# A change to a kernel

A Trainium2 kernel in Tile. Each change is traced through the code before it is run; then its result is given, and at the end why.

## The inputs

From the reference program:

~~~python
D_MODEL = 1024
BATCH = 1
SEQ = 256
DEPTH = 1
SSM_WIDTH = D_MODEL // 2
SSM_GROUP = 16
SSM_GROUPS = SSM_WIDTH // SSM_GROUP
SSM_STATE = 64
NSA_HEADS = 8
NSA_KV_GROUPS = 2
HEADS_PER_GROUP = NSA_HEADS // NSA_KV_GROUPS
HEAD_DIM = 64
NSA_WIDTH = NSA_HEADS * HEAD_DIM
CMP_STRIDE = 16
CMP_BLOCK = 2 * CMP_STRIDE
CMP_HIDDEN = 2 * HEAD_DIM
SEL_BLOCK = 64
SEL_TOP_K = 16
WINDOW = 512
Q_BLOCK = 128
D_FF = 4 * D_MODEL
N_MIXERS = 2
KV_WIDTH = 3 * 2 * NSA_KV_GROUPS * HEAD_DIM
IN_WIDTH = SSM_WIDTH + NSA_WIDTH + KV_WIDTH + 3 * NSA_HEADS + N_MIXERS * D_MODEL
EPS = 1e-6
NEG_INF = -1e30
FORCE_BONUS = 1e4
DEPTH_2 = 2
N_RET_LAYERS = (DEPTH_2 + 1) // 2
N_MLA_LAYERS = DEPTH_2 // 2
MIX_WIDTH = D_MODEL
MEM_LEN = 256
MEM_HEADS = 4
MEM_HEAD_DIM = 64
MEM_WIDTH = MEM_HEADS * MEM_HEAD_DIM
TOK_WIDTH = MIX_WIDTH - MEM_WIDTH
RET_HEADS = 6
RET_DK = 128
RET_DV = TOK_WIDTH // RET_HEADS
RET_CHUNK = 128
RET_IN = 4 * TOK_WIDTH + MEM_WIDTH
MLA_HEADS = 6
MLA_NOPE = 64
def setup_inputs(seed=0):
    out = dict(first_inputs(seed))
    for name, value in second_inputs(seed + 1).items():
        if name != "x":
            out[name + "_2"] = value
    return out
def setup_inputs(seed=0):
    import zlib
    import numpy as np
    out = dict(_drawn_inputs(seed))
    spreads = {}
    factors = {'norm1_g': 4.948,
     'ssm_a_re': 200.0,
     'ssm_b_re': 3.183,
     'ssm_b_im': 3.204,
     'ssm_c_re': 3.229,
     'ssm_c_im': 3.231,
     'ssm_b_glu': 26.531,
     'cmp_pe_k': 8.0,
     'q_norm_g': 8.0,
     'k_norm_g': 8.0,
     'mem_norm_2': 64.0,
     'ret_head_norm_2': 200.0,
     'mla_q_norm_2': 62.401,
     'mla_kv_norm_2': 52.096,
     'cmp_pe_v': 3.073,
     'norm2_g': 3.197,
     'norm_gains_2': 5.163,
     'ret_log_decay_2': 2.906}
    for name, (base, spread) in spreads.items():
        noise = np.random.default_rng([zlib.crc32(name.encode()), seed]).standard_normal(out[name].shape)
        drawn = base * np.exp(spread * noise) if base else spread * noise
        out[name] = __import__('jax').numpy.asarray(drawn.astype(out[name].dtype))
    for name, factor in factors.items():
        out[name] = (out[name] * factor).astype(out[name].dtype)
    return out
~~~

## The kernel

This version passes the check below. Parts that the changes do not touch are left out, as marked.

~~~python
from contextlib import ExitStack, nullcontext
import numpy as np
import concourse.bass as bass
import concourse.tile as tile
from concourse import mybir
from concourse.masks import make_identity
F32 = mybir.dt.float32
F32R = mybir.dt.float32r
I32 = mybir.dt.int32
AF = mybir.ActivationFunctionType
ALU = mybir.AluOpType
PSUM = bass.MemoryType.PSUM
P = 128
# ... lines 14 to 18 left out
def _matrices():
    m = {}
    o1, o2, o3, o4 = 512, 1024, 1792, 1816
# ... lines 22 to 51 left out
MATS = _matrices()
def _unit_table():
    t, off = {}, 0
    for name, (_, _, K, N, uk, un) in MATS.items():
        nk = K // P
# ... lines 57 to 61 left out
UNITS, WTOTAL = _unit_table()
def _weights(inputs):
    parts = []
    for name, (src, pick, K, N, uk, un) in MATS.items():
# ... lines 66 to 72 left out
def _layout(inputs):
# ... lines 74 to 82 left out
    st = lambda x: np.ascontiguousarray(x[0].reshape(16, P).T)
# ... lines 84 to 98 left out
    for n, k in enumerate(("ssm_c_re", "ssm_c_im")):
# ... lines 100 to 107 left out
    pe = lambda x: x[0].reshape(16, P).T
# ... lines 109 to 112 left out
    a["pos"] = np.ascontiguousarray(f["positions_2"].reshape(2, P).T)
# ... lines 114 to 118 left out
def _constants():
# ... lines 120 to 124 left out
    c["btab"] = np.ascontiguousarray(bt.astype(np.float32))
# ... lines 126 to 133 left out
    c["vld"] = np.ascontiguousarray((t >= 31).astype(np.float32).reshape(2, P).T)
    r = np.arange(P)
    mk = ((r[:, None] // 16) == np.arange(8)[None, :]).astype(np.float32)
    c["vmask"] = np.ascontiguousarray(mk)
    d = np.arange(384, dtype=np.float32)[None, :] - P - t[:P, None]
    c["rl"] = np.ascontiguousarray(np.stack([np.maximum(d, 0), np.maximum(-d, 0)], axis=1))
    inv = [1.0 / (10000.0 ** (np.arange(0, n, 2, dtype=np.float64) / n)) for n in (128, 32)]
# ... lines 141 to 150 stand in the diff
        self.tc, self.nc, self.i, self.out, self.ctx = tc, tc.nc, ins, out, ctx
        self.dbg = {}
        ec = ctx.enter_context
        self.cp = ec(tc.tile_pool(name="cp", bufs=1))
        self.wp = ec(tc.tile_pool(name="wp", bufs=1))
        self.xp = self.np = None
        self.mrs = [None, None]
        self.un = 0
        self.hp = ec(tc.tile_pool(name="hp", bufs=1))
        self.pp = ec(tc.tile_pool(name="pp", bufs=1, space=PSUM))
        self.have, self.subs, self.copies, self.left = {}, {}, {}, {}
        order = [key for name in ("u", "q", "kvb", "kva", "mg") for key in UNITS if key[0] == name]
        self.ahead = dict(zip(order, order[1:]))
        self.n = 0
    def nm(self, s):
        self.n += 1
        return f"{s}_{self.n}"
    def ps(self, tag, bufs=None):
        b = {"mm": 2, "tr": 2}.get(tag, 1)
        return self.pp.tile([P, 512], F32, tag=tag, name=self.nm(tag), bufs=b)
    def sb(self, pool, shape, tag, dt=F32, bufs=1):
        return pool.tile(list(shape), dt, tag=tag, name=self.nm(tag), bufs=bufs)
# ... lines 173 to 175 left out
    def mm(self, out, l, r, start, stop, **kw):
        self.nc.tensor.matmul(out, l, r, start=start, stop=stop, **kw)
    def tr(self, out, src):
        n = src.shape[0]
        self.nc.tensor.transpose(out, src, self.idn[:n, :n])
    def unit(self, name, n, k):
# ... lines 182 to 185 left out
        if a is not None and a not in self.have and self.have[key][1] == 2:
# ... lines 187 to 192 left out
    def load(self, key, parts=1):
        nc = self.nc
        off, uk, un = UNITS[key]
        w = uk * un
# ... lines 197 to 207 left out
        src = self.i["wts"][off:off + P * w].rearrange("(p n) -> p n", p=P)
# ... lines 209 to 216 left out
    def raw_unit(self, name, n, k):
        off, uk, un = UNITS[name, n, k]
# ... lines 219 to 222 left out
    def mm3(self, out, x, w, start, stop):
        (xh, xl), (wh, wl) = x, w
        self.mm(out, xh, wh, start, False)
        self.mm(out, xh, wl, False, False)
        self.mm(out, xl, wh, False, stop)
    def proj(self, out, name, n, hT, w=None):
        _, _, K, _, uk, un = MATS[name]
        nk = K // P
# ... lines 231 to 236 left out
    def split(self, hi, lo, src):
        self.nc.scalar.copy(hi, src)
        self.nc.vector.tensor_sub(lo, src, hi.bitcast(F32))
    def rsqrt(self, pool, ms, n, tag="rs"):
        rows = ms.shape[0]
# ... lines 242 to 275 left out
        pt = self.ps("tr")
# ... lines 277 to 280 left out
    def norm(self, pool, t, g, spool=None, sq=None):
        nc = self.nc
        hi = self.sb(self.hp, [P, 8, P], f"hTh{t}", F32R)
        lo = self.sb(self.hp, [P, 8, P], f"hTl{t}", F32R)
# ... lines 285 to 292 left out
    def resid(self, pool, t, acc, gain=None, tag=None):
# ... lines 294 to 313 left out
            pt = self.ps("tr")
# ... lines 315 to 324 left out
    def ffn(self, pool, t, hT, rstd, up, down, nch, width):
        nc = self.nc
        acc = [self.ps(f"acc{2 * t}"), self.ps(f"acc{2 * t + 1}")]
        nb = width // P
        total = nch * nb
        prev = None
        for j in range(nch + 1):
            cur = None
            if j < nch:
                pm = self.ps("mm")
# ... lines 335 to 344 left out
                pt = self.ps("tr")
# ... lines 346 to 350 left out
                cur = (hh, hl)
# ... lines 352 to 362 left out
            prev = cur
        return acc
    def mix_out(self, t, hT, name):
        if hT[0].shape[2] > P:
            hT = [x[:, :, t * P:(t + 1) * P] for x in hT]
        acc = [self.ps(f"acc{2 * t}"), self.ps(f"acc{2 * t + 1}")]
# ... lines 369 to 391 left out
        for _ in self.drive_gen(gens, lag):
# ... lines 393 to 401 left out
    def sincos(self, pool, ang, sn, cs, n, after=None):
        nc, v = self.nc, self.nc.vector
        MAGIC = 12582912.0
        two = 2.0 * np.pi
        parts, rest = [], two
        for _ in range(4):
# ... lines 408 to 416 left out
        src = ang
        for c in parts:
            v.scalar_tensor_tensor(m, k, -c, src, op0=ALU.mult, op1=ALU.add)
            src = m
# ... lines 421 to 433 left out
        nc.scalar.activation(a, a, AF.Tanh, scale=GC)
        nc.vector.tensor_scalar(a, a, 0.5, 0.5, op0=ALU.mult, op1=ALU.add)
        nc.vector.tensor_mul(out, a, y)
    def ssm_setup(self, pool, np_):
# ... lines 438 to 440 left out
        def sb(s, tag):
            if list(s) != [P, 16]:
                return self.sb(pool, s, tag)
            used[0] += 1
            return small[:, used[0] - 1, :]
        sp = sb([P, 48], "sp")
        nc.sync.dma_start(sp, self.i["sp"])
        ar, ai, ldt = sp[:, 0:16], sp[:, 16:32], sp[:, 32:48]
        self.sB = sb([P, 4, 2, P], "sB")
# ... lines 450 to 458 left out
        Bt = sb([P, 2, 16, 16], "Bt")
        At = sb([P, 2, 16, 8], "At")
        for T in (Bt, At):
            v.memset(T[:, 0, :, 0:1], 1.0)
            v.memset(T[:, 1, :, 0:1], 0.0)
        sn, cs = sb([P, 16], "sn"), sb([P, 16], "cs")
# ... lines 465 to 472 left out
        def ext(T, n, ec, es):
            bc = lambda e: e.unsqueeze(2).to_broadcast([P, 16, n])
            t1, t2 = self.sb(pool, [P, 16, n], "cstt", bufs=2), self.sb(pool, [P, 16, n], "cstt", bufs=2)
            a, b = T[:, 0, :, 0:n], T[:, 1, :, 0:n]
            v.tensor_mul(t1, a, bc(ec))
            v.tensor_mul(t2, b, bc(es))
            v.tensor_sub(T[:, 0, :, n:2 * n], t1, t2)
            v.tensor_mul(t1, a, bc(es))
            v.tensor_mul(t2, b, bc(ec))
            v.tensor_add(T[:, 1, :, n:2 * n], t1, t2)
        abr, abi, nr = sb([P, 16], "abr"), sb([P, 16], "abi"), sb([P, 16], "nr")
        v.tensor_mul(abr, self.r, cs)
        v.tensor_mul(abi, self.r, sn)
        v.tensor_scalar_add(nr, abr, -1.0)
        self.r2 = sb([P, 16], "r2")
        v.tensor_mul(self.r2, self.r, self.r)
        g = nc.gpsimd
        bc = lambda x: x.unsqueeze(2).to_broadcast([P, 16, 32])
        def mac(e, out, x, y, op, pin=False):
            u1 = self.K0.rearrange("p i (a c) -> p (i a) c", c=32) if e is g else self.sB1[:, 0:2].rearrange("p i n (a c) -> p (i n a) c", c=32)
# ... lines 493 to 497 left out
        self.sB1 = self.sb(pool, [P, 4, 2, P], "sB1")
        self.K0 = sb([P, 4, P], "K0")
        bs = self.sb(np_, [P, 2, 16, 32], "PT", bufs=2)
# ... lines 501 to 507 left out
        v.reciprocal(den, den)
# ... lines 509 to 513 left out
        v.tensor_mul(fi, nr, ai)
        v.tensor_mul(t1, abi, ar)
        v.tensor_sub(fi, fi, t1)
        v.tensor_mul(fi, fi, den)
        nfi = sb([P, 16], "nfi")
# ... lines 519 to 525 stand in the diff
        C0, C1 = ([self.sC[:, m, n] for n in (0, 1)] for m in (0, 1))
        mac(g, C0[0], cr, (fr, fi), 1)
        mac(g, C0[1], cr, (fi, fr), -1)
        yield
        ab = self.sb(np_, [P, 2, 16, 32], "PT", bufs=2)
# ... lines 531 to 535 left out
        sq(e[0], e[1], cs, sn)
        for T, steps in ((Bt, (1, 2, 4, 8)), (At, (1, 2, 4))):
            for n in steps:
                ext(T, n, *e)
                if not (T is At and n == 4):
# ... lines 541 to 543 left out
        self.Bt, self.At = Bt, At
# ... lines 545 to 547 left out
        for n in (0, 1):
            pt = self.ps("tr")
            for i in range(4):
                self.tr(pt[:, i * P:(i + 1) * P], ab[n][:, 4 * i:4 * i + 4, :].rearrange("p j c -> p (j c)"))
            nc.scalar.copy(self.sB1[:, :, n, :], pt.rearrange("p (i s) -> p i s", i=4))
        yield
        g.memset(self.K0, 0.0)
        pt = self.ps("tr")
        for i in range(4):
            for n in (0, 1):
                for jj in range(4):
                    j = 4 * i + jj
                    self.mm(pt[32 * jj:32 * jj + 32, 32 * i:32 * i + 32], bs[n][:, j, :], self.sC[:, 0, n, j, :], n == 0, n == 1, tile_position=(0, 32 * jj))
# ... lines 561 to 568 stand in the diff
        sb = lambda s, tag: self.sb(pool, s, tag)
        pos = sb([P, 2], "pos")
        posi = self.sb(pool, [P, 2], "posi", I32)
        nc.sync.dma_start(posi, self.i["pos"])
        inv = sb([P, 80], "inv")
# ... lines 574 to 576 left out
        for t in (0, 1):
            v.tensor_scalar_mul(ang[:, 80 * t:80 * t + 80], inv, pos[:, t:t + 1])
        self.rsn = self.sb(self.cp, [P, 160], "rsn")
        self.rcs = self.sb(self.cp, [P, 160], "rcs")
# ... lines 581 to 658 stand in the diff
        y = self.sb(pool, [P, 256], "sy")
        u = self.uT[:, i].rearrange("p a t -> p (a t)")
        nc.vector.scalar_tensor_tensor(y, u, self.sdb[:, i:i + 1], yps[:, 0:256], op0=ALU.mult, op1=ALU.add)
        self.gelu(pool, y, [P, 256], "sg", u)
    def ssm_glu(self, pool):
# ... lines 664 to 667 left out
        for i in range(4):
            pm = self.ps("mm")
            for k in range(4):
                self.mm(pm[:, :256], w[:, k, P * i:P * i + P], self.uT[:, k].rearrange("p a t -> p (a t)"), k == 0, k == 3)
            th = self.sb(pool, [P, 256], ("sy", "sga")[i % 2])
            nc.scalar.activation(th, pm[:, :256], AF.Tanh, scale=0.5, bias=hb[:, i:i + 1])
            nc.vector.tensor_scalar(th, th, 0.5, 0.5, op0=ALU.mult, op1=ALU.add)
            nc.vector.tensor_mul(th, th, self.uT[:, i].rearrange("p a t -> p (a t)"))
            nat = lambda x: x[:, i, :].rearrange("p (t a) -> p a t", a=2)
            self.split(nat(self.ysh), nat(self.ysl), th.rearrange("p (a t) -> p a t", a=2))
    def nsa_setup(self, pool):
        nc, v = self.nc, self.nc.vector
        sb = lambda s, tag, b=1: self.sb(pool, s, tag, bufs=b)
        self.ngt = sb([P, 4], "ngt")
# ... lines 682 to 689 stand in the diff
        pe = sb([P, 2, 16], "cpe")
        nc.sync.dma_start(pe, self.i["cpe"])
        for i in (0, 1):
            nc.gpsimd.memset(self.XT[i][:, 256:], 0.0)
            nc.gpsimd.tensor_copy(self.XT[i][:, 256:272], pe[:, i, :])
    def head_norm(self, pool, src, n):
        nc, v = self.nc, self.nc.vector
        sq = self.sb(pool, [P, 2, 256], "ns1", bufs=2).rearrange("p a k -> p (a k)")
        nc.scalar.activation(sq[:, :n * 64], src, AF.Square, scale=0.125)
        ms = self.sb(pool, [P, 8], "nms", bufs=2)
        v.tensor_reduce(ms[:, :n], sq[:, :n * 64].rearrange("p (h d) -> p h d", h=n), axis=mybir.AxisListType.X, op=ALU.add)
        v.tensor_scalar_add(ms[:, :n], ms[:, :n], EPS)
        r = self.rsqrt(pool, ms[:, :n], n, tag="nr")
        s3 = src.rearrange("p (h d) -> p h d", h=n)
        nc.gpsimd.tensor_mul(s3, s3, r.unsqueeze(2).to_broadcast([P, n, 64]))
    def proj_then(self, out, name, n, hT, todo, after=1):
        for k, _ in enumerate(self.proj(out, name, n, hT)):
# ... lines 707 to 711 left out
    def block1_proj(self, sp, pool, t):
# ... lines 713 to 716 left out
        tok = slice(t * P, (t + 1) * P)
        todo = []
        def flip(src, n):
            pt = self.ps("tr")
            for c in range(n):
                self.tr(pt[:, c * P:(c + 1) * P], src[:, c * P:(c + 1) * P])
            return pt
        pm = self.ps("mm")
        yield from self.proj(pm, "u", 0, hT)
        u = self.sb(pool, [P, 512], "q", bufs=2)
        nc.scalar.mul(u, pm, r)
        def u_rest(u=u):
            v.tensor_copy(self.uT[:, :, :, 64 * t:64 * t + 64], flip(u, 4).rearrange("p (c t a) -> p c a t", c=4, a=2))
        todo.append(u_rest)
        pm = self.ps(f"acc{t}")
        yield from self.proj_then(pm, "q", 0, hT, todo, 0)
        q = self.sb(pool, [P, 512], "q", bufs=2)
# ... lines 734 to 740 stand in the diff
        hr = self.sb(pool, [P, 1], "hr", bufs=2)
        v.tensor_scalar_mul(hr, r, 0.5)
        cmpx = self.sb(pool, [P, 512], "q", bufs=2)[:, :256]
        nc.scalar.mul(cmpx, pm[:, :256], r)
        nc.scalar.activation(self.gts[:, t, :], pm[:, 256:280], AF.Tanh, scale=hr)
        v.tensor_scalar(self.gts[:, t, :], self.gts[:, t, :], 0.5, 0.5, op0=ALU.mult, op1=ALU.add)
        def c_rest(cmpx=cmpx):
            pt = flip(cmpx, 2)
            for i in (0, 1):
                src = pt[:, i * P:(i + 1) * P].rearrange("p (a b) -> p b a", b=2)
                for par in (0, 1):
                    for g in (0, 1):
                        o = self.XT[i][64 * par:64 * par + 64, P * g + 64 * t:P * g + 64 * t + 64]
                        s = src[64 * g:64 * g + 64, par, :]
                        (nc.scalar.copy if par else v.tensor_copy)(o, s)
        todo.append(c_rest)
        pm = self.ps(f"acc{2 + t}")
        yield from self.proj_then(pm, "kva", 0, hT, todo, 0)
        k = self.sb(pool, [P, 512], "q", bufs=2)[:, :256]
        nc.scalar.mul(k, pm[:, :256], r)
        nc.scalar.mul(self.V[:, t, :], pm[:, 256:], r)
        self.head_norm(pool, k, 4)
# ... lines 763 to 769 stand in the diff
            pm = self.ps("mm")
            yield from self.proj_then(pm, "mg", n, hT, todo)
            nc.scalar.activation(self.th[t][:, 512 * n:512 * n + 512], pm, AF.Tanh, scale=hr)
    def compress(self, pool):
        nc, v = self.nc, self.nc.vector
        sb = lambda s, tag, b=1: self.sb(pool, s, tag, bufs=b)
        XT, ngt = self.XT, self.ngt
# ... lines 777 to 780 left out
        ph = self.ps("tr")
        for o in range(16):
            for i in (0, 1):
                self.mm(ph[64 * i:64 * i + 48, :P], XT[i][:, o:o + 8 * 47 + 1:8], self.w1[i][:, o, :], o == 0, o == 15, tile_position=(0, 64 * i))
        for i in (0, 1):
            nc.scalar.copy(H[64 * i:64 * i + 48, :], ph[64 * i:64 * i + 48, :P])
        yield
        pt = self.ps("tr")
# ... lines 789 to 793 left out
        v.tensor_add(h0, p3[:, :, :32], cb.to_broadcast([P, 2, 32]))
# ... lines 795 to 797 left out
        hk = sb([P, 2, 16], "hk")
        v.memset(hk, 0.0)
        v.tensor_copy(hk[:, :, :15], hid[0])
        pt = self.ps("tr")
        for g in (0, 1):
            self.mm(pt[:16, 64 * g:64 * g + 64], hk[:, g, :], cw2[:, :64], True, True)
        kc = sb([P, 128], "s8", 2)[:16]
        nc.scalar.copy(kc, pt[:16, :128])
        sq = sb([P, 128], "s8", 2)[:16]
        nc.scalar.activation(sq, kc, AF.Square, scale=0.125)
        ms = sb([16, 2], "kcm")
        v.tensor_reduce(ms, sq.rearrange("p (h d) -> p h d", h=2), axis=mybir.AxisListType.X, op=ALU.add)
        v.tensor_scalar_add(ms, ms, EPS)
        r = self.rsqrt(pool, ms, 2, tag="nr")
        k3 = kc.rearrange("p (h d) -> p h d", h=2)
# ... lines 813 to 823 stand in the diff
        pt = self.ps("tr")
        self.mm(pt[:, :64], hv.rearrange("p a g c -> p (a g c)"), cw2[:, 64:], True, True)
        yield
        vm = sb([P, 8], "vm")
        nc.sync.dma_start(vm, self.i["vmask"])
        self.vblk = sb([P, 8, 64], "vblk")
        v.tensor_mul(self.vblk, pt[:, :64].unsqueeze(1).to_broadcast([P, 8, 64]), vm.unsqueeze(2).to_broadcast([P, 8, 64]))
        bc = sb([P, 256], "btab", 2).rearrange("p (t c) -> p t c", t=2)
        nc.sync.dma_start(bc, self.i["bc"])
        vld = sb([P, 2], "vld")
        nc.sync.dma_start(vld, self.i["vld"])
        self.PcT = sb([P, 256], "PcT")
# ... lines 836 to 842 stand in the diff
            v.tensor_reduce(mx, s, axis=mybir.AxisListType.X, op=ALU.max)
            v.tensor_sub(s, s, mx.unsqueeze(2).to_broadcast([P, 8, 16]))
            nc.scalar.activation(s, s, AF.Exp)
            sm = sb([P, 8], "csm", 2)
            v.tensor_reduce(sm, s, axis=mybir.AxisListType.X, op=ALU.add)
            v.reciprocal(sm, sm)
            gv = self.gts[:, t, 0:8].rearrange("p (g c) -> p c g", g=2)
            v.scalar_tensor_tensor(sm.rearrange("p (c g) -> p c g", g=2), sm.rearrange("p (c g) -> p c g", g=2), vld[:, t:t + 1], gv, op0=ALU.mult, op1=ALU.mult)
            v.tensor_mul(s, s, sm.unsqueeze(2).to_broadcast([P, 8, 16]))
# ... lines 852 to 905 stand in the diff
        for b in (0, 1):
            for g in (0, 1):
                rows = slice(64 * g, 64 * g + 64)
                cols = slice(P * b + 64 * g, P * b + 64 * g + 64)
                self.mm(o[rows, 0:256], self.V[:, 0, cols], PT[g][:, b, 0, :], False, False, tile_position=(0, 64 * g))
            for g in (0, 1):
                rows = slice(64 * g, 64 * g + 64)
                cols = slice(P * b + 64 * g, P * b + 64 * g + 64)
                self.mm(o[rows, P:256], self.V[:, 1, cols], PT[g][:, b, 1, P:], False, b == 1, tile_position=(0, 64 * g))
        self.nc.vector.tensor_copy(self.yn[:, c, :], o[:, :256])
    def mem_prep(self, pool):
        nc, v = self.nc, self.nc.vector
        self.mem = self.new_mix()
        for t in (0, 1):
            mT = self.sb(self.np, [P, 8, P], "memT", bufs=1)
            nc.sync.dma_start(mT, self.i["memT"][t])
            hi, lo = (x[:, :, t * P:(t + 1) * P] for x in self.mem)
            g = self.gain(2)
            for c in range(8):
                self.tc.keep_in_program_order(nc.scalar.mul(hi[:, c, :], mT[:, c, :], g[:, c:c + 1]))
                v.scalar_tensor_tensor(lo[:, c, :], mT[:, c, :], g[:, c:c + 1], hi[:, c, :].bitcast(F32), op0=ALU.mult, op1=ALU.subtract)
                if c % 4 == 3:
                    yield
            if self.mrs[t] is None:
                self.mrs[t] = self.norm_stats(pool, mT, f"mrs{t}", pin=True)
                yield
    def memory(self, pool, l, mkT, mv, tags):
        nc = self.nc
        def one(t):
            pm = self.ps(tags[t])
            yield from self.proj(pm, f"mk{l}", 0, [x[:, :, t * P:(t + 1) * P] for x in self.mem])
            mk = self.sb(pool, [P, 256], "qm", bufs=2)
            nc.scalar.mul(mk, pm[:, :256], self.mrs[t])
            nc.scalar.mul(mv[:, t, :], pm[:, 256:], self.mrs[t])
            pt = self.ps("tr")
# ... lines 941 to 944 left out
    def nsa_chain(self, pool):
        yield from self.compress(pool)
        yield
        yield from self.nsa_heads(pool)
    def order(self, D, st, S, N, sp):
        for k in range(3):
            next(D)
# ... lines 952 to 968 left out
    def block1_mix(self):
        nc, v, tc = self.nc, self.nc.vector, self.tc
        with ExitStack() as es:
# ... lines 972 to 974 left out
            with ExitStack() as es2:
                sp = es2.enter_context(tc.tile_pool(name="b1s", bufs=1))
                np_ = es2.enter_context(tc.tile_pool(name="b1n", bufs=1))
                self.uT = self.sb(sp, [P, 4, 2, P], "uT")
# ... lines 979 to 981 left out
                st = self.ssm_setup(sp, np_)
# ... lines 983 to 987 left out
                S = self.ssm_steps(sp)
# ... lines 989 to 999 left out
            def merge(t):
# ... lines 1001 to 1003 left out
                for n in (0, 1):
# ... lines 1005 to 1007 left out
                        pm = self.ps("mm")
# ... lines 1009 to 1012 left out
                    pt = self.ps("tr")
# ... lines 1014 to 1016 left out
                    lo = ml[:, 4 * n:4 * n + 4, :].rearrange("p c t -> p (c t)")
                    nc.scalar.mul(ho, pt, 0.5)
                    v.scalar_tensor_tensor(lo, pt, 0.5, ho.bitcast(F32), op0=ALU.mult, op1=ALU.subtract)
                acc = yield from self.mix_out(t, (mh, ml), "wo")
# ... lines 1021 to 1025 left out
    def stage1(self, pool, t):
        self.flush(pool, t)
        h, r = self.norm(pool, t, self.gain(1))
        acc = yield from self.ffn(pool, t, h, r, "up", "dn", 8, 512)
        self.resid(pool, t, acc)
        yield from self.stage_ffn(pool, t, 0, 0, t == 1)
    def stage_ffn(self, pool, t, l, i, leave=False):
        b = 3 + 6 * l + 4 * i
        h, r = self.norm(pool, t, self.gain(b))
        acc = yield from self.ffn(pool, t, h, r, f"gu{l}{i}", f"fd{l}{i}", 11, 256)
# ... lines 1036 to 1040 left out
    def run(self):
# ... lines 1042 to 1052 left out
        with ExitStack() as es:
            pool = es.enter_context(self.tc.tile_pool(name="f1", bufs=1))
            self.xp = es.enter_context(self.tc.tile_pool(name="f1x", bufs=1))
# ... lines 1056 to 1071 left out
    def attention(self, pool, heads, stags, otags):
        nc, v = self.nc, self.nc.vector
        n = len(heads)
        ss, PTs, o = {}, {}, None
        for i in range(n + 3):
            if i < n:
                q, k = heads[i][0:2]
                sp = self.ps(stags[i % len(stags)])
                kw = {"tile_position": (heads[i][4], 0)} if heads[i][4] is not None else {}
                for t in (0, 1):
                    self.mm(sp[:, 256 * t:256 * t + 256], q[:, t * P:(t + 1) * P], k, True, True, **kw)
                mn, sm = self.sb(pool, [P, 2], "amn", bufs=4), self.sb(pool, [P, 2], "asm", bufs=4)
                s = ss[i] = self.sb(pool, [P, 2, 256], "as", bufs=3)
                v.tensor_reduce(mn, sp.rearrange("p (t k) -> p t k", t=2), axis=mybir.AxisListType.X, op=ALU.max, negate=True)
                for t in (0, 1):
                    nc.scalar.activation(s[:, t, :], sp[:, 256 * t:256 * t + 256], AF.Exp, bias=mn[:, t:t + 1], accum_out=sm[:, t:t + 1])
                v.reciprocal(sm, sm)
                v.tensor_mul(s, s, sm.unsqueeze(2).to_broadcast([P, 2, 256]))
            if 2 <= i < n + 2:
                s = ss.pop(i - 2)
                pt = self.ps("tr")
# ... lines 1093 to 1095 left out
                PTs[i - 2] = PT = self.sb(pool, [P, 512], "aPT", bufs=3)
                nc.scalar.copy(PT, pt)
            if i >= 3 and heads[i - 3][3] is not None:
# ... lines 1099 to 1102 left out
                for kt in (0, 1):
                    for m, (vv, rows) in enumerate(vs):
                        kw = {"tile_position": (0, rows.start)} if len(vs) > 1 else {}
                        self.mm(o[rows, :256], vv(kt), PTs[first + m][:, 256 * kt:256 * kt + 256], kt == 0, kt == 1, **kw)
                self.split(out[0], out[1], o[:, :256])
            yield
    def mem_heads(self, qmT, mkT, mv, mix):
        heads = []
        for c in (0, 1):
            vs = [(lambda kt, h=2 * c + g: mv[:, kt, 64 * h:64 * h + 64], slice(64 * g, 64 * g + 64)) for g in (0, 1)]
            for g in (0, 1):
                rows = slice(64 * g, 64 * g + 64)
                out = tuple(m[:, 6 + c, :] for m in mix) if g else None
                heads.append((qmT[rows, c, :], mkT[rows, c, :], vs, out, 64 * g))
        return heads
    def qm_evac(self, pool, t, src, qmT):
# ... lines 1119 to 1122 left out
        nc.scalar.mul(qm, src, r8)
        pt = self.ps("tr")
        for c in (0, 1):
            self.tr(pt[:, c * P:(c + 1) * P], qm[:, c * P:(c + 1) * P])
        nc.vector.tensor_copy(qmT[:, :, t * P:(t + 1) * P], pt[:, :256].rearrange("p (c t) -> p c t", c=2))
    def layer_mix(self, l):
        tc = self.tc
# ... lines 1130 to 1136 stand in the diff
                    acc = yield from (W if t == 0 else self.mix_out(t, mix, f"wo{l}"))
                    self.resid(pool, t, acc, self.gain(3 + 6 * l + 3))
                    yield from self.stage_ffn(pool, t, l, 1)
                    if l == 0:
                        yield from self.stage_ffn(pool, t, 1, 0, t == 1)
                self.xp = es2.enter_context(tc.tile_pool(name=f"f2{l}x", bufs=1))
                self.un, self.XB = 0, XB2[l]
                F = self.drive_gen([tail(0), tail(1)])
                if l == 0:
                    for _ in range(16):
                        next(F)
                    self.weave(F, self.mem_prep(pool))
                self.weave(F)
                self.xp = None
    def decay(self, pool, mp):
# ... lines 1152 to 1157 left out
        for h in range(6):
# ... lines 1159 to 1163 left out
            self.D.append(d)
            yield
        for _ in range(8):
            yield
        for d in self.D:
            self.tc.keep_in_program_order(nc.scalar.activation(d, d, AF.Exp))
    def new_mix(self):
        return [self.sb(self.np, [P, 8, 256], f"mx{i}", F32R) for i in (0, 1)]
    def retention(self, pool):
        nc, v, g = self.nc, self.nc.vector, self.nc.gpsimd
        sb = lambda s, tag, b=1, dt=F32: self.sb(pool, s, tag, dt, bufs=b)
# ... lines 1175 to 1177 left out
        qkT = [sb([P, 6, 256], "qT"), sb([P, 6, 256], "kT")]
        V = sb([P, 2, 768], "V")
        sg = [sb([P, 768], f"sg{t}") for t in (0, 1)]
        hT = [None, None]
        tab = lambda T, t, n: T[:, 80 * t:80 * t + 64].unsqueeze(1).to_broadcast([P, n, 64])
        def proj_a(t):
            self.flush(pool, t)
            hT[t], self.rs[t] = self.norm(pool, t, self.gain(3 + 2))
            pm = self.ps("mm")
# ... lines 1187 to 1191 left out
            for i, nm in enumerate(("rq", "rk")):
                r = (self.rs[t], rk)[i]
                for n in (0, 1):
                    pm = self.ps(("mm", f"acc{t}")[n])
# ... lines 1196 to 1199 left out
                    o3 = t2.rearrange("p (h d) -> p h d", d=128)
# ... lines 1201 to 1205 left out
                        pt = self.ps("tr")
# ... lines 1207 to 1211 left out
                pm = self.ps(("mm", f"acc{t}")[n])
# ... lines 1213 to 1218 left out
                pm = self.ps("mm")
# ... lines 1220 to 1227 left out
        ys = {}
        def heads():
            for n in (0, 1):
                yp = [self.ps("acc1"), self.ps("acc3")]
                for hh in range(3):
                    h = 3 * n + hh
                    sp = self.ps("acc0" if h % 2 == 0 else "acc2")
                    S = sb([P, 2, 256], "as", 3).rearrange("p a b -> p (a b)")
# ... lines 1236 to 1258 left out
        def gate(t):
            tok = slice(t * P, (t + 1) * P)
# ... lines 1261 to 1263 left out
                pt = self.ps("tr")
# ... lines 1265 to 1270 left out
        A = self.attention(pool, self.mem_heads(qmT, mkT, mv, mix), ("acc2", "acc3"), ("acc1",))
        self.weave(A, self.drive_gen([proj_g(0), proj_g(1)], 1))
        gate(0)
        W = self.mix_out(0, mix, "wo0")
# ... lines 1275 to 1277 left out
    def mla(self, pool):
        nc, v, g = self.nc, self.nc.vector, self.nc.gpsimd
        sb = lambda s, tag, b=1, dt=F32: self.sb(pool, s, tag, dt, bufs=b)
# ... lines 1281 to 1283 left out
        qT, kT = sb([96, 6, 256], "mqT"), sb([96, 6, 256], "mkTt")
        V = sb([P, 2, 6, 128], "mV")
# ... lines 1286 to 1294 left out
        def stream(t):
            self.flush(pool, t)
            hT, self.rs[t] = self.norm(pool, t, self.gain(3 + 6 + 2))
            pm = self.ps("mm")
# ... lines 1299 to 1301 left out
            hi, lo = sb([P, 3, P], f"cTh{t}", 1, F32R), sb([P, 3, P], f"cTl{t}", 1, F32R)
            def c_rest():
                pt = self.ps("tr")
# ... lines 1305 to 1349 left out
            pt = self.ps("tr")
# ... lines 1351 to 1355 left out
                    pt = self.ps("tr")
# ... lines 1357 to 1362 left out
        for i, _ in enumerate(self.drive_gen([stream(0), stream(1)])):
# ... lines 1364 to 1368 left out
        W = self.mix_out(0, mix, "wo1")
        for i, _ in enumerate(self.attention(pool, heads, ("mm",), ("acc2", "acc3"))):
# ... lines 1371 to 1398 left out
~~~

## The check

Each version is built for the chip and then run in the instruction-level simulator with its race detector on. The run must end, and the outputs must be finite and agree with the reference within bounds. A version can fail by a data race, a semaphore race, a deadlock, NaN or inf, wrong values, a read of memory that it has not written, or a refusal by the build. The simulator fills memory that was never written with NaN and refuses most reads of bytes that still belong to an earlier tile. Tile gives a tile its slot at its first write; tiles of one tag take their slots in the order in which the code first writes them, while other ready work may be reordered; a deadlock over slots is found when the kernel is built. The race detector takes semaphore waits and drains, with what follows from them, as order. Queue order serves between TensorE's matmuls and transposes, except in the row-tile case below; on another engine it does not order a compute instruction's write after an earlier compute instruction's read, whatever the distance. It also counts as data races, when nothing orders them, two engines on one PSUM bank and 32-partition quadrant, reads included; two matmuls from different row tiles of one tiling mode into one bank and quadrant; and two Pool instructions in which different Q7 cores both read or both write the same 16 partitions, the cores being counted from each operand's start partition. A wait on an engine's compute instruction covers its earlier compute instructions. Most reads of SBUF or PSUM bytes last written under another tensor's name are refused, padding included.

## Change 1, to the kernel above

~~~diff
--- before.py
+++ after.py
@@ -141,10 +141,10 @@
     inv = np.concatenate(inv).astype(np.float32)
     c["inv"] = np.ascontiguousarray(np.broadcast_to(inv, (P, 80)))
     return c
-XB1, XB2 = (1, 1), ((1, 1), (2, 1))
+XB1, XB2, XBM = (2, 1), ((2, 1), (3, 1)), ((1, 0), (1, 1))
 class Prog:
     L = 1
-    WB = 4
+    WB = 3
     RB = 2
     HALF = 4
     def __init__(self, ctx, tc, ins, out):
@@ -519,7 +519,8 @@
         v.tensor_scalar_mul(nfi, fi, -1.0)
         nai = sb([P, 16], "nai")
         v.tensor_scalar_mul(nai, abi, -1.0)
-        cr = [x.rearrange("p a (b c) -> p (a b) c", c=32) for x in (self.kT, self.V)]
+        cr = self.sb(np_, [P, 2, 256], "ns1", bufs=2), self.V
+        cr = [x.rearrange("p a (b c) -> p (a b) c", c=32) for x in cr]
         for n in (0, 1):
             nc.sync.dma_start(cr[n], self.i["sc"][:, n])
         self.sC = sb([P, 2, 2, 16, 32], "sC")
@@ -561,8 +562,11 @@
         for jj in range(4):
             rows = slice(32 * jj, 32 * jj + 32)
             v.tensor_copy(self.K0[rows, :, rows], pt[rows, :P].rearrange("p (i c) -> p i c", i=4))
-        self.X = [sb([P, 2, 129], f"X{n}") for n in range(3)]
+        self.X = [sb([P, 2, 2, 129], f"X{n}") for n in range(3)]
         for x in self.X:
+            g.memset(x[:, :, :, 0:1], 0.0)
+        self.RD = [sb([P, 2, P], f"RD{n}") for n in range(2)]
+        for x in self.RD:
             g.memset(x[:, :, 0:1], 0.0)
     def rope_tables(self, pool):
         nc, v = self.nc, self.nc.vector
@@ -581,78 +585,69 @@
         self.sincos(pool, ang, self.rsn, self.rcs, 160)
         self.rns = self.sb(self.cp, [P, 160], "rns")
         v.tensor_scalar_mul(self.rns, self.rsn, -1.0)
-    def ssm_table(self, pool, j):
+    def ssm_table(self, pool, m):
         g = self.nc.gpsimd
-        T = self.sb(pool, [P, 2, P], "cst", bufs=2)
-        A = [self.At[:, i, j, 0:8].unsqueeze(2).to_broadcast([P, 8, 16]) for i in (0, 1)]
-        B = [self.Bt[:, i, j, :].unsqueeze(1).to_broadcast([P, 8, 16]) for i in (0, 1)]
-        C = [T[:, i].rearrange("p (a b) -> p a b", a=8) for i in (0, 1)]
-        tmp = self.sb(pool, [P, 8, 16], "cstt", bufs=2)
-        g.tensor_mul(C[0], A[0], B[0])
-        g.tensor_mul(tmp, A[1], B[1])
-        g.tensor_sub(C[0], C[0], tmp)
-        tmp = self.sb(pool, [P, 8, 16], "cstt", bufs=2)
-        g.tensor_mul(C[1], A[0], B[1])
-        g.tensor_mul(tmp, A[1], B[0])
-        g.tensor_add(C[1], C[1], tmp)
+        T = self.sb(pool, [P, 2, 2, P], "cst", bufs=2)
+        sh = [P, 2, 8, 16]
+        js = slice(2 * m, 2 * m + 2)
+        A = [self.At[:, n, js, 0:8].unsqueeze(3).to_broadcast(sh) for n in (0, 1)]
+        B = [self.Bt[:, n, js, :].unsqueeze(2).to_broadcast(sh) for n in (0, 1)]
+        C = [T[:, n].rearrange("p j (a b) -> p j a b", a=8) for n in (0, 1)]
+        for n in (0, 1):
+            tmp = self.sb(pool, sh, "cstt", bufs=2)
+            g.tensor_mul(C[n], A[0], B[n])
+            g.tensor_mul(tmp, A[1], B[1 - n])
+            (g.tensor_add if n else g.tensor_sub)(C[n], C[n], tmp)
         return T
-    def ssm_tile(self, pool, j, T, ys):
+    def ssm_states(self, pool, m):
         nc, v, g = self.nc, self.nc.vector, self.nc.gpsimd
-        i, jj = j // 4, j % 4
-        rows = slice(32 * jj, 32 * jj + 32)
-        bu = self.ps("acc0")
+        T = self.ssm_table(pool, m)
+        i = m // 2
+        bu = [self.ps("acc0"), self.ps("acc1")]
         for n in (0, 1):
-            o = bu[:, P * n:P * n + P]
-            self.mm(o, self.sB1[rows, i, n, :], self.uT[rows, i, 0, :], True, False, tile_position=(32 * jj, 0))
-            self.mm(o, self.sB[rows, i, n, :], self.uT[rows, i, 1, :], False, True, tile_position=(32 * jj, 0))
-        C = T[:, 0, :].unsqueeze(1).to_broadcast([P, 2, P])
-        S = T[:, 1, :].unsqueeze(1).to_broadcast([P, 2, P])
-        bv = bu[:, :256].rearrange("p (i t) -> p i t", i=2)
-        k = lambda tag: self.sb(pool, [P, 2, P], tag, bufs=2 if tag[0] == "t" else 1)
-        ta, tb, w, z = k("ta"), k("tb"), k("w"), k("z")
-        v.tensor_mul(ta, bv, C)
-        v.tensor_mul(tb, bv, S)
-        g.tensor_add(w[:, 0], ta[:, 0], tb[:, 1])
-        g.tensor_sub(w[:, 1], ta[:, 1], tb[:, 0])
+            for a, B in enumerate((self.sB1, self.sB)):
+                for q in (0, 1):
+                    jj = 2 * (m % 2) + q
+                    rows = slice(32 * jj, 32 * jj + 32)
+                    self.mm(bu[q][:, P * n:P * n + P], B[rows, i, n, :], self.uT[rows, i, a, :], a == 0, a == 1, tile_position=(32 * jj, 0))
+        ta, tb = self.sb(pool, [P, 2, 2, P], "ta", bufs=2), self.sb(pool, [P, 2, 2, P], "tb", bufs=2)
+        for q in (0, 1):
+            bv = bu[q][:, :256].rearrange("p (n t) -> p n t", n=2)
+            for n, o in enumerate((ta, tb)):
+                v.tensor_mul(o[:, :, q, :], bv, T[:, n, q, :].unsqueeze(1).to_broadcast([P, 2, P]))
+        g.tensor_add(ta[:, 0], ta[:, 0], tb[:, 1])
+        g.tensor_sub(ta[:, 1], ta[:, 1], tb[:, 0])
+        RD = self.RD[m % 2]
+        nc.scalar.copy(RD[:, :, 1:], self.r2[:, 2 * m:2 * m + 2].unsqueeze(2).to_broadcast([P, 2, 127]))
         yield
-        rr = self.r2[:, j:j + 1].to_broadcast([P, P])
+        flat = lambda x: x.rearrange("p n j t -> p n (j t)")
+        cs = [T[:, n].rearrange("p j t -> p (j t)").unsqueeze(1).to_broadcast([P, 2, 256]) for n in (0, 1)]
+        fa, fb = flat(ta), flat(tb)
         for n in (0, 1):
-            v.tensor_tensor_scan(z[:, n], rr, w[:, n], 0.0, op0=ALU.mult, op1=ALU.add)
-        ta, tb, x = k("ta"), k("tb"), self.X[j % 3]
-        v.tensor_mul(ta, z, C)
-        v.tensor_mul(tb, z, S)
-        g.tensor_sub(x[:, 0, 1:], ta[:, 0], tb[:, 1])
-        g.tensor_add(x[:, 1, 1:], tb[:, 0], ta[:, 1])
-        yield
-        yield
-        yps = ys[i]
-        kw = dict(tile_position=(0, 32 * jj))
-        for n in (0, 1):
-            self.mm(yps[rows, 0:P], self.sC[:, 1, n, j, :], x[:, n, 0:P], False, n == 1, **kw)
-        for n in (0, 1):
-            self.mm(yps[rows, P:256], self.sC[:, 0, n, j, :], x[:, n, 1:], n == 0, n == 1, **kw)
+            v.tensor_tensor_scan(fb[:, n], RD.rearrange("p j t -> p (j t)"), fa[:, n], 0.0, op0=ALU.mult, op1=ALU.add)
+        v.tensor_mul(fa, fb, cs[0])
+        v.tensor_mul(fb, fb, cs[1])
+        x = self.X[m % 3]
+        g.tensor_sub(x[:, 0, :, 1:], ta[:, 0], tb[:, 1])
+        g.tensor_add(x[:, 1, :, 1:], tb[:, 0], ta[:, 1])
+    def ssm_out(self, pool, i):
+        y = self.ps("tr")
+        self.mm(y[:, 0:P], self.K0[:, i, :], self.uT[:, i, 0, :], True, False)
+        for par in (0, 1):
+            for n in (0, 1):
+                for jj in range(4):
+                    rows = slice(32 * jj, 32 * jj + 32)
+                    x = self.X[(2 * i + jj // 2) % 3][:, n, jj % 2, par:par + P]
+                    self.mm(y[rows, P * par:P * par + P], self.sC[:, 1 - par, n, 4 * i + jj, :], x, par == 1 and n == 0, n == 1, tile_position=(0, 32 * jj))
+        self.ssm_y(pool, i, y)
     def ssm_steps(self, pool):
-        Ts = [self.ssm_table(pool, 0), self.ssm_table(pool, 1)]
-        st = {}
-        ys = {}
-        for j in range(19):
-            if j >= 3:
-                i = (j - 3) // 4
-                if (j - 3) % 4 == 0:
-                    ys[i] = self.ps("acc1")
-                    self.mm(ys[i][:, 0:P], self.K0[:, i, :], self.uT[:, i, 0, :], True, False)
-                next(st[j - 3], None)
-                if (j - 3) % 4 == 3:
-                    self.ssm_y(pool, i, ys[i])
-            if j < 16:
-                st[j] = self.ssm_tile(pool, j, Ts[j], ys)
-                next(st[j])
-                if j + 2 < 16:
-                    Ts.append(self.ssm_table(pool, j + 2))
-            if 1 <= j < 17:
-                next(st[j - 1])
-            if 2 <= j < 18:
-                next(st[j - 2])
+        st = [self.ssm_states(pool, m) for m in range(8)]
+        for x in "s0 s1 s0 s2 s1 o0 s3 s2 s4 s3 o1 s5 s4 s6 s5 o2 s7 s6 s7 o3".split():
+            i = int(x[1])
+            if x[0] == "o":
+                self.ssm_out(pool, i)
+            else:
+                next(st[i], None)
             yield
     def ssm_y(self, pool, i, yps):
         nc = self.nc
@@ -682,8 +677,8 @@
         nc.sync.dma_start(self.ngt, self.i["ng"])
         self.g8 = sb([P, 1], "g8")
         v.tensor_scalar_mul(self.g8, self.ngt[:, 0:1], 0.125)
-        self.qT = sb([P, 4, 256], "qT")
-        self.kT = sb([P, 2, 256], "kT")
+        self.qT = [self.sb(pool, [P, 4, 256], f"qT{i}", F32R) for i in (0, 1)]
+        self.kT = [self.sb(pool, [P, 2, 256], f"kT{i}", F32R) for i in (0, 1)]
         self.V = sb([P, 2, 256], "V")
         self.gts = sb([P, 2, 24], "gts")
         self.XT = [sb([P, 392], f"XT{i}") for i in (0, 1)]
@@ -734,7 +729,10 @@
         nc.scalar.mul(q, pm, r)
         self.head_norm(pool, q, 8)
         def q_rest(q=q):
-            nc.scalar.mul(self.qT[:, :, tok], flip(q, 4).rearrange("p (c t) -> p c t", c=4), self.g8)
+            x = flip(q, 4).rearrange("p (c t) -> p c t", c=4)
+            hi, lo = (y[:, :, tok] for y in self.qT)
+            nc.scalar.mul(hi, x, self.g8)
+            v.scalar_tensor_tensor(lo, x, self.g8, hi.bitcast(F32), op0=ALU.mult, op1=ALU.subtract)
         todo.append(q_rest)
         pm = self.ps("mm")
         yield from self.proj(pm, "kvb", 0, hT)
@@ -763,7 +761,10 @@
         def k_rest(k=k):
             pt = flip(k, 2)
             for c in range(2):
-                nc.scalar.mul(self.kT[:, c, tok], pt[:, c * P:(c + 1) * P], self.ngt[:, 2 + c:3 + c])
+                hi, lo = (y[:, c, tok] for y in self.kT)
+                x, gk = pt[:, c * P:(c + 1) * P], self.ngt[:, 2 + c:3 + c]
+                nc.scalar.mul(hi, x, gk)
+                v.scalar_tensor_tensor(lo, x, gk, hi.bitcast(F32), op0=ALU.mult, op1=ALU.subtract)
         todo.append(k_rest)
         self.th[t] = self.sb(self.b1, [P, UW], "g8k", bufs=2)
         for n in range(4):
@@ -813,11 +814,13 @@
         v.tensor_mul(k3, k3, r.unsqueeze(2).to_broadcast([16, 2, 64]))
         pt = self.ps("tr")
         self.tr(pt[:, :16], kc)
-        self.kcT = sb([P, 2, 16], "kcT")
-        v.memset(self.kcT, 0.0)
+        kcT = sb([P, 2, 16], "hk")
+        v.memset(kcT, 0.0)
         for g in (0, 1):
             s = slice(64 * g, 64 * g + 64)
-            v.tensor_scalar_mul(self.kcT[s, g, :], pt[s, :16], ngt[s, 1:2])
+            v.tensor_scalar_mul(kcT[s, g, :], pt[s, :16], ngt[s, 1:2])
+        kch, kcl = (self.sb(pool, [P, 32], f"kc{i}", F32R) for i in (0, 1))
+        self.split(kch, kcl, kcT.rearrange("p g c -> p (g c)"))
         hv = sb([P, 8, 16], "cs8").rearrange("p (a g) c -> p a g c", a=4)
         v.memset(hv, 0.0)
         v.tensor_copy(hv[:, :, :, :15].rearrange("p a g c -> p a g c"), hid[1].unsqueeze(1).to_broadcast([P, 4, 2, 15]))
@@ -836,7 +839,7 @@
         for t in (0, 1):
             pt = self.ps("tr")
             for c in range(4):
-                self.mm(pt[:, 32 * c:32 * c + 32], self.qT[:, c, t * P:(t + 1) * P], self.kcT.rearrange("p g c -> p (g c)"), True, True)
+                self.mm3(pt[:, 32 * c:32 * c + 32], [x[:, c, t * P:(t + 1) * P] for x in self.qT], (kch, kcl), True, True)
             s = sb([P, 8, 16], "cs8", 1)
             v.tensor_add(s.rearrange("p h c -> p (h c)"), pt[:, :P], bc[:, t, :])
             mx = sb([P, 8], "cmx", 2)
@@ -852,54 +855,54 @@
             pt2 = self.ps("tr")
             self.tr(pt2[:, :P], s.rearrange("p h c -> p (h c)"))
             nc.scalar.copy(self.PcT[:, t * P:(t + 1) * P], pt2[:, :P])
-    def nsa_head(self, pool, c, g, PT):
+    def nsa_pair(self, pool, c, PTs):
         nc, v = self.nc, self.nc.vector
-        h = c + 4 * g
-        rows = slice(64 * g, 64 * g + 64)
-        B = self.sb(pool, [P, 256], "btab", bufs=2)
-        nc.sync.dma_start(B, self.i["btab"][h])
-        mn = self.sb(pool, [P, 2, 2], "nmn", bufs=2)
-        sm = self.sb(pool, [P, 2, 2], "nsm", bufs=2)
-        ss = []
+        Bs, mn, sm, ss = [], [], [], {}
+        for g in (0, 1):
+            Bs.append(self.sb(pool, [P, 256], "btab", bufs=2))
+            nc.sync.dma_start(Bs[g], self.i["btab"][c + 4 * g])
+            mn.append(self.sb(pool, [P, 2, 2], "nmn", bufs=2))
+            sm.append(self.sb(pool, [P, 2, 2], "nsm", bufs=2))
         for t in (0, 1):
             nk = P * (t + 1)
-            sp = self.ps(f"acc{2 + t}")
-            sv = sp[:, :2 * nk].rearrange("p (b k) -> p b k", b=2)
-            self.mm(sv, self.qT[rows, c, t * P:(t + 1) * P], self.kT[rows, :, 0:nk], True, True, tile_position=(64 * g, 0))
-            s = self.sb(pool, [P, 2, nk], f"ns{t}", bufs=2)
-            for b in (0, 1):
-                v.tensor_tensor_reduce(out=s[:, b, :nk], in0=sv[:, b, :], in1=B[:, 256 - nk:], scale=-1.0, scalar=3e38, op0=ALU.add, op1=ALU.min, accum_out=mn[:, t, b:b + 1])
-            for b in (0, 1):
-                nc.scalar.activation(s[:, b, :nk], s[:, b, :nk], AF.Exp, scale=-1.0, bias=mn[:, t, b:b + 1], accum_out=sm[:, t, b:b + 1])
-            ss.append(s)
+            sp = [self.ps(f"acc{2 + g}") for g in (0, 1)]
+            sv = [x[:, :2 * nk].rearrange("p (b k) -> p b k", b=2) for x in sp]
+            for n, (x, y) in enumerate(((0, 0), (0, 1), (1, 0))):
+                for g in (0, 1):
+                    rows = slice(64 * g, 64 * g + 64)
+                    self.mm(sv[g], self.qT[x][rows, c, t * P:(t + 1) * P], self.kT[y][rows, :, 0:nk], n == 0, n == 2, tile_position=(64 * g, 0))
+            for g in (0, 1):
+                s = ss[g, t] = self.sb(pool, [P, 2, nk], f"ns{t}", bufs=2)
+                for b in (0, 1):
+                    v.tensor_tensor_reduce(out=s[:, b, :nk], in0=sv[g][:, b, :], in1=Bs[g][:, 256 - nk:], scale=-1.0, scalar=3e38, op0=ALU.add, op1=ALU.min, accum_out=mn[g][:, t, b:b + 1])
+                for b in (0, 1):
+                    nc.scalar.activation(s[:, b, :nk], s[:, b, :nk], AF.Exp, scale=-1.0, bias=mn[g][:, t, b:b + 1], accum_out=sm[g][:, t, b:b + 1])
         yield
-        v.reciprocal(sm, sm)
-        v.tensor_mul(sm, sm, self.gts[:, :, 8 + h:24:8])
-        for t in (0, 1):
-            s, nk = ss[t], P * (t + 1)
-            for b in (0, 1):
-                v.tensor_scalar_mul(s[:, b, :nk], s[:, b, :nk], sm[:, t, b:b + 1])
-            pt = self.ps("tr")
-            for b in (0, 1):
-                for k in range(t + 1):
-                    m = b * (t + 1) + k
-                    self.tr(pt[:, m * P:(m + 1) * P], s[:, b, k * P:(k + 1) * P])
-            src = pt[:, :2 * nk].rearrange("p (b k t) -> p b k t", b=2, k=t + 1)
-            nc.scalar.copy(PT[:, :, 0:t + 1, t * P:(t + 1) * P], src)
+        for g in (0, 1):
+            h = c + 4 * g
+            v.reciprocal(sm[g], sm[g])
+            v.tensor_mul(sm[g], sm[g], self.gts[:, :, 8 + h:24:8])
+            for t in (0, 1):
+                s, nk = ss[g, t], P * (t + 1)
+                if t:
+                    for b in (0, 1):
+                        nc.scalar.mul(s[:, b], s[:, b], sm[g][:, t, b:b + 1])
+                else:
+                    v.tensor_mul(s, s, sm[g][:, t, :].unsqueeze(2).to_broadcast([P, 2, nk]))
+                pt = self.ps("tr")
+                for b in (0, 1):
+                    for k in range(t + 1):
+                        m = b * (t + 1) + k
+                        self.tr(pt[:, m * P:(m + 1) * P], s[:, b, k * P:(k + 1) * P])
+                src = pt[:, :2 * nk].rearrange("p (b k t) -> p b k t", b=2, k=t + 1)
+                (v.tensor_copy if t else nc.scalar.copy)(PTs[g][:, :, 0:t + 1, t * P:(t + 1) * P], src)
+            yield
     def nsa_heads(self, pool):
-        prev, PTs = None, {}
-        for m in range(9):
-            cur = None
-            if m < 8:
-                PTs[m] = self.sb(pool, [P, 2, 2, 256], "PT", bufs=2)
-                cur = self.nsa_head(pool, m // 2, m % 2, PTs[m])
-                next(cur)
-            if prev is not None:
-                next(prev, None)
-            if m >= 2 and m % 2 == 0:
-                self.nsa_values(m // 2 - 1, PTs[m - 2], PTs[m - 1])
-            prev = cur
-            yield
+        for c in range(4):
+            PTs = [self.sb(pool, [P, 2, 2, 256], "PT", bufs=2) for _ in (0, 1)]
+            yield from self.nsa_pair(pool, c, PTs)
+            self.nsa_values(c, *PTs)
+        yield
     def nsa_values(self, c, *PT):
         o = self.ps("mm")
         self.mm(o[:, :256], self.vblk[:, 2 * c:2 * c + 2, :].rearrange("p g d -> p (g d)"), self.PcT, True, False)
@@ -1130,7 +1133,10 @@
         with ExitStack() as es:
             with ExitStack() as es2:
                 pool = es2.enter_context(tc.tile_pool(name=f"m{l}", bufs=1))
+                self.xp = es2.enter_context(tc.tile_pool(name=f"m{l}x", bufs=1))
+                self.un, self.XB = 0, XBM[l]
                 mix, W = (self.retention if l == 0 else self.mla)(pool)
+                self.xp = None
             with ExitStack() as es2:
                 pool = es2.enter_context(tc.tile_pool(name=f"f2{l}", bufs=1))
                 def tail(t):
~~~

### Trace

1. The hunks, in order.
- Constants: `XB1`, `XB2` grow, `XBM` is new, `WB` 4→3 (weight slots).
- `ssm_setup`: `cr[0]` moves from `self.kT` to a new "ns1" tile in `np_`.
- `self.X` becomes three [P,2,2,129] tiles; `RD0`, `RD1` [P,2,128] are new.
- `ssm_table`, `ssm_states`, `ssm_out`, `ssm_steps`: two states per step; PSUM acc0, acc1, "tr"; tags cst, cstt, ta, tb.
- `nsa_setup`: `qT`, `kT` become F32R hi/lo pairs.
- `q_rest`, `k_rest`: ScalarE writes hi and VectorE writes lo from one "tr" bank.
- `compress`: `kcT` under tag "hk", split into `kc0`, `kc1`; `mm3` for scores.
- `nsa_pair`, `nsa_heads`: both groups together; acc2, acc3, "tr"; tags btab, nmn, nsm, ns0, ns1, PT.
- `layer_mix`: new pool `m{l}x`, `self.XB = XBM[l]`.

2. Weight slots. The lines of `unit` and `load` that use `WB`, `XB`, `self.xp` are left out, including the meaning of the 0 in `XBM[0] = (1, 0)`. Nothing is concluded there.

3. `cr[0]` in "ns1". Shape [P,2,256] rearranges to [P,16,32], written whole by `dma_start(cr[n], self.i["sc"][:, n])` before `mac` reads it. `head_norm` and `ns{t}` at t=1 share the tag with the same 2 KiB. The readers `mac(g, C0[..], cr, ..)` depend on setup data, not on a later "ns1" tile, so the slot comes free.

4. `bu` matmuls, m=0: q=0 uses rows 0:32 into acc0, q=1 rows 32:64 into acc1; m=1: rows 64:96 and 96:128; m=7: i=3, jj=2,3. Do two row tiles meet in one bank? Within a step each row tile has its own bank. Across steps acc0 takes tile 0 then tile 64, but the new tile of tag acc0 (bufs 1) is written only after the release of the old, which follows the VectorE reads `v.tensor_mul(o[:, :, q, :], bv, ...)`, which wait on the matmuls. Per bank the order is n=0 start, n=0 stop, n=1 start, n=1 stop, so the second start finds the first group finished. Both banks have VectorE as the only reader.

5. Slots ta, tb, cst (bufs 2). Order: s0 allocates slot A, s1 slot B, s0 finishes and frees A, s2 takes A, s1 finishes, s3 takes B, s2 finishes, s4, s3, s5, s4, s6, s5, s7, s6, s7. Each first phase of m follows the second phase of m−2 in code, so at most two tiles are live. The table for m is built in the first phase, since the generator body starts at the first `next`. No cycle over these slots.

6. `RD[m % 2]`. Column 0 of each j is zero from `g.memset(x[:, :, 0:1], 0.0)`; columns 1:128 come from `nc.scalar.copy`. RD0: written in s0, read by the scan in the second s0, rewritten in s2 afterwards; RD1: s1, second s1, s3. The zero at flat position 128 resets the scan for the second state, and at position 0 it multiplies the initial 0.0. `r2[:, 2m:2m+2]` ends at 14:16.

7. Second phase. The scan reads `fa[:, n]` (the rotated input) and writes `fb[:, n]`; tb's earlier contents were consumed by the two GpSimd ops. `fa = z·C`, then `fb = z·S` in place; real = ta0 − tb1, imaginary = tb0 + ta1, as before. The first phase `ta[:,0] += tb[:,1]`, `ta[:,1] -= tb[:,0]` matches the old `w`. All Pool operands start at partition 0.

8. `X[m % 3]` against `ssm_out`. Writes occur at the second s. Sequence: X0←m0 (pos 3), X1←m1 (5), o0 (6) reads X0, X1; X2←m2 (8), X0←m3 (10), o1 (11) reads `(2+0)%3=2`, `3%3=0`; X1←m4 (13), X2←m5 (15), o2 (16) reads 4%3=1, 5%3=2; X0←m6 (18), X1←m7 (19), o3 reads 0, 1. Every read finds the intended state, none overwritten early. Slices `par:par+P` are 0:128 and 1:129 in 129 columns; column 0 is the memset.

9. `ssm_out` flags. The K0 matmul starts over all 128 partitions, columns 0:128, setting those bits. par=0 adds n=0, n=1 for all four jj with `sC[:, 1]`. par=1, n=0 starts per quadrant jj, after all par=0 writes; the Trainium skill (PSUM — Partial Sum Buffer) states that a start clears bits of the bank only on the quadrants written and leaves the data, so columns 0:128 keep their sums and n=1 adds to 128:256. All use row position 0. `ssm_y` reads `yps[:, 0:256]` at once on VectorE; no yield lies inside, so the "tr" tile is short-lived. It overwrites `uT[:, i]` with gelu: o0 writes i=0 after s0, s1 matmuls; o1 (i=1) after first s2, s3; o3 after s7. s3 and s4 read i=1 and i=2 before o1 and o2.

10. `q_rest`, `k_rest`. ScalarE and VectorE read one bank. The lo op reads `hi`, so it waits on that ScalarE op. In `k_rest` the ScalarE read at c=1 follows the VectorE read at c=0 with no data link; is that a bank conflict? Both touch the one tile `pt`, and Tile serializes same-bank pairs of two engines within a tensor. Each VectorE op has one PSUM input; `g8` and `gk` are SBUF pointer scalars. Both t halves fill `qT` 0:256 and `kT` 0:256.

11. `kcT` under "hk" (bufs 1). The old `hk` is last read by the two `cw2` matmuls, earlier in code; the new tile is fully memset under its own name. `split` writes all 32 columns of `kch`, `kcl`. `mm3` per c: start, add, stop on columns 32c:32c+32, groups in sequence; output 128 partitions from base 0, moving width 32, both operands F32R.

12. Score matmuls. g=0 (row tile 0) goes to acc2, g=64 rows to acc3, so row tiles never share a bank. t=1: `sv` is [P,2,256] = 512 fp32, one bank. Terms hh, hl, lh with start at n=0, stop at n=2. Operands are F32R with K=64 and `tile_position=(64*g, 0)`; on F32R with a row tile position the Trainium skill does not say. The output covers 128 columns from partition 0, so the forced full column group that the skill mentions for float32r is met.

13. Slots in `nsa_pair`. btab, nmn, nsm: two tiles per pair, bufs 2; `bc` in "btab" is released within `compress`. ns0: tiles (g0,t0), (g1,t0); ns1: (g0,t1), (g1,t1): two live each, freed by the transposes before the next pair. acc2 for t=1 waits on the t=0 reduces, which need `Bs`, ns0 and nmn. PT: two per c, freed by `nsa_values`. Whether a `head_norm` "ns1" tile interleaves depends on `order`, whose lines are left out; `k_rest` must precede these matmuls, and it follows the last `head_norm`.

14. Scaling and PT. t=0 broadcasts `sm[g][:, 0, :]` over [P,2,128]; t=1 uses ScalarE with a pointer. PT receives k=0 columns 0:128 (t=0), k=0,1 columns 128:256 (t=1); `nsa_values` reads `[:, b, 0, :]` and `[:, b, 1, P:]`, all written. Each `pt` has one reading engine. `ssm_steps` now yields 20 times against 19, `nsa_heads` 13 against 9; the drivers are left out.

15. Space. In b1s/b1n per partition: qT +4096, kT +2048, X +3096, RD +2048, cst +2048, ta/tb +4096, w/z −2048, kc under +300: about 15.3 KiB. One weight slot leaves `wp`, and `XB` grows; unit sizes are left out, so the total cannot be formed.

16. Weighing. The printed lines show no certain fault: banks, flags, slot orders and state indices all close. The remaining risks are a build refusal on space or on F32R row-tiled matmuls, then a slot deadlock with `WB = 3`; those on space and slots rest on omitted lines. The riskiest new access is the read of X in `ssm_out`, closed by the order string "s0 s1 s0 s2 s1 o0 ..." with `% 3`. The forecast is a pass.

Verdict before the run: it passes the check (chance of passing: 66 in 100).

### Result

The version passed the check. It also gave the right result on a Trainium2 chip.

## Why change 1 passed

A near version failed with a data race:

~~~text
PsumBankConflict: PSUM bank conflict (core 0): PE WRITE(acc0_160_898) and the earlier PE WRITE(acc0_160_898) both use PSUM bank 4, partitions 0-31, and nothing orders them: the earlier instruction is PE instruction #306 and engine PE is only synchronized with PE instructions through #290. PSUM collision: two Tensor Engine matmuls from different row tiles (stationary operands at SBUF partitions 0 and 32, tiling mode 32x128) write the same PSUM bank quadrant (partitions 0-127 and 0-127) without ordering. The PE array runs different row tiles of one tiling mode concurrently; on trn2 this is NRT error 1004 (PSUM_COLLISION) at 4 or more fp32 columns per matmul and silently wrong sums at 1-2 colum [cut]
~~~

From that version to this one (the hunks that bear on the fault; one other is left out):

~~~diff
--- before.py
+++ after.py
@@ -600,41 +600,35 @@
             (g.tensor_add if n else g.tensor_sub)(C[n], C[n], tmp)
         return T
-    def ssm_states(self, pool, i):
+    def ssm_states(self, pool, m):
         nc, v, g = self.nc, self.nc.vector, self.nc.gpsimd
+        T = self.ssm_table(pool, m)
+        i = m // 2
         bu = [self.ps("acc0"), self.ps("acc1")]
+        for n in (0, 1):
+            for a, B in enumerate((self.sB1, self.sB)):
+                for q in (0, 1):
+                    jj = 2 * (m % 2) + q
+                    rows = slice(32 * jj, 32 * jj + 32)
+                    self.mm(bu[q][:, P * n:P * n + P], B[rows, i, n, :], self.uT[rows, i, a, :], a == 0, a == 1, tile_position=(32 * jj, 0))
+        ta, tb = self.sb(pool, [P, 2, 2, P], "ta", bufs=2), self.sb(pool, [P, 2, 2, P], "tb", bufs=2)
         for q in (0, 1):
-            for n in (0, 1):
-                for a, B in enumerate((self.sB1, self.sB)):
-                    for m in (0, 1):
-                        jj = 2 * m + q
-                        rows = slice(32 * jj, 32 * jj + 32)
-                        o = bu[m][:, 256 * n + P * q:256 * n + P * q + P]
-                        self.mm(o, B[rows, i, n, :], self.uT[rows, i, a, :], a == 0, a == 1, tile_position=(32 * jj, 0))
+            bv = bu[q][:, :256].rearrange("p (n t) -> p n t", n=2)
+            for n, o in enumerate((ta, tb)):
+                v.tensor_mul(o[:, :, q, :], bv, T[:, n, q, :].unsqueeze(1).to_broadcast([P, 2, P]))
+        g.tensor_add(ta[:, 0], ta[:, 0], tb[:, 1])
+        g.tensor_sub(ta[:, 1], ta[:, 1], tb[:, 0])
+        RD = self.RD[m % 2]
+        nc.scalar.copy(RD[:, :, 1:], self.r2[:, 2 * m:2 * m + 2].unsqueeze(2).to_broadcast([P, 2, 127]))
+        yield
         flat = lambda x: x.rearrange("p n j t -> p n (j t)")
-        cs, ts = [], []
-        for m in (0, 1):
-            T = self.ssm_table(pool, 2 * i + m)
-            cs.append([T[:, n].rearrange("p j t -> p (j t)").unsqueeze(1).to_broadcast([P, 2, 256]) for n in (0, 1)])
-            bv = bu[m].rearrange("p (n t) -> p n t", n=2)
-            ta, tb = self.sb(pool, [P, 2, 256], "ta", bufs=2), self.sb(pool, [P, 2, 256], "tb", bufs=2)
-            v.tensor_mul(ta, bv, cs[m][0])
-            v.tensor_mul(tb, bv, cs[m][1])
-            g.tensor_add(ta[:, 0], ta[:, 0], tb[:, 1])
-            g.tensor_sub(ta[:, 1], ta[:, 1], tb[:, 0])
-            nc.scalar.copy(self.RD[m][:, :, 1:], self.r2[:, 4 * i + 2 * m:4 * i + 2 * m + 2].unsqueeze(2).to_broadcast([P, 2, 127]))
-            ts.append((ta, tb))
-            yield
-        for m in (0, 1):
-            ta, tb = ts[m]
-            rd = self.RD[m].rearrange("p j t -> p (j t)")
-            for n in (0, 1):
-                v.tensor_tensor_scan(tb[:, n], rd, ta[:, n], 0.0, op0=ALU.mult, op1=ALU.add)
-            v.tensor_mul(ta, tb, cs[m][0])
-            v.tensor_mul(tb, tb, cs[m][1])
-            x = self.X[(2 * i + m) % 3]
-            j2 = lambda y: y.rearrange("p (j t) -> p j t", j=2)
-            g.tensor_sub(x[:, 0, :, 1:], j2(ta[:, 0]), j2(tb[:, 1]))
-            g.tensor_add(x[:, 1, :, 1:], j2(tb[:, 0]), j2(ta[:, 1]))
-            yield
+        cs = [T[:, n].rearrange("p j t -> p (j t)").unsqueeze(1).to_broadcast([P, 2, 256]) for n in (0, 1)]
+        fa, fb = flat(ta), flat(tb)
+        for n in (0, 1):
+            v.tensor_tensor_scan(fb[:, n], RD.rearrange("p j t -> p (j t)"), fa[:, n], 0.0, op0=ALU.mult, op1=ALU.add)
+        v.tensor_mul(fa, fb, cs[0])
+        v.tensor_mul(fb, fb, cs[1])
+        x = self.X[m % 3]
+        g.tensor_sub(x[:, 0, :, 1:], ta[:, 0], tb[:, 1])
+        g.tensor_add(x[:, 1, :, 1:], tb[:, 0], ta[:, 1])
     def ssm_out(self, pool, i):
         y = self.ps("tr")
~~~

The weakest place is the `bu` matmuls in `ssm_states`, which use 32-row tiles (`tile_position=(32 * jj, 0)`) and write all 128 partitions. Two matmuls from different row tiles of one tiling mode may not write one bank and quadrant without a wait or an explicit drain between them, and queue order does not count. The message states this rule, and the Trainium skill (PSUM — Partial Sum Buffer) agrees, reporting error 1004 at 4 or more fp32 columns.

The line that holds it is `self.mm(bu[q][:, P * n:P * n + P], ...)` with `jj = 2 * (m % 2) + q`. Each tile of acc0 or acc1 receives one row tile: acc0 gets rows 0:32 or 64:96, acc1 gets 32:64 or 96:128. The row tile changes only with a new tile of the tag (bufs 1), which waits for the VectorE reads of the old one. The earlier `ssm_tile` was protected the same way, with one `self.ps("acc0")` per j.

The near version wrote `bu[m][:, 256 * n + P * q:...]` with `jj = 2 * m + q`. For m=0, q=0 (partition 0) and q=1 (partition 32) both landed in one acc0 tile, matching "SBUF partitions 0 and 32, tiling mode 32x128" and `acc0_160_898`. Disjoint columns did not separate them. The near version on a chip: not run.

The trace in hindsight. The forecast was right. Step 4 decided it: one row tile per bank, with the slot release ordering the change of tile. Step 16 named the read of X as the riskiest access; the near run points to `bu`.

Step 15 is false in "about 15.3 KiB". It omits "cstt", which by the printed lines grows from 2×512 to 2×1024 bytes, and the 128 bytes of the removed "kcT" tag. The sum is 15,640 + 1,024 − 128 = 16,536 bytes, 16.1 KiB.

Steps 2, 13, 14 and 15 rested on left-out lines. The result settles space, F32R row-tiled matmuls and the `WB = 3` slot doubt for this kernel.

To carry over. When a change batches matmuls with different row `tile_position` values, list for each PSUM tile which row tiles write it. Different columns of a one-bank PSUM tile share its bank, so row tiles of one tiling mode that write the same quadrants each need their own PSUM tile, or a wait or an explicit drain between them.
